# Two-layer transformer with four attention branches, gated merge and FFN

A Trainium2 kernel in Tile, and a series of changes to it. Each change is traced through the code, then its result is given.

The kernel runs two layers over 512 tokens of width 1024, with activations held as eight [128 features, 512 tokens] chunks, and ends in a final norm written to `outT`. Weights arrive by sync-queue DMA in [128, 1024] blocks; `load_unit` splits each into F32R high and low parts, and every weight product is three matmuls into a PSUM bank. `Norm.add` squares each chunk on the scalar engine and collects the squares in `acc`; `rstd` sums them over features into `vps` with a column of ones, takes the inverse root by Newton steps, and spreads it over all partitions in `rb`. Four branches of softmax or retention heads are gated and summed into `merged`, then projected by `w_out` and followed by a convolved, Silu-gated feed-forward. Tiles come from tagged pools with a fixed number of slots, and the framework derives waits from which instructions write and read each tile.

## The inputs

The reference program's inputs, by name, type and shape:

~~~text
x: float32 [1, 512, 1024]
attn_norm: float32 [2, 1024]
w_in: float32 [2, 1024, 9420]
forget_bias: float32 [2, 8]
ret_norm: float32 [2, 512]
attn_sinks: float32 [2, 8]
w_branch: float32 [2, 4, 512, 1024]
w_out: float32 [2, 1024, 1024]
ffn_norm: float32 [2, 1024]
w_up: float32 [2, 1024, 5632]
conv_w: float32 [2, 3, 5632]
conv_b: float32 [2, 5632]
w_down: float32 [2, 2816, 1024]
final_norm: float32 [1024]
~~~

## The kernel

This version passes the check below.

~~~python
from contextlib import ExitStack
import numpy as np
import concourse.bass as bass
import concourse.tile as tile
from concourse import mybir
F32 = mybir.dt.float32
F32R = mybir.dt.float32r
I32 = mybir.dt.int32
BF16 = mybir.dt.bfloat16
AF = mybir.ActivationFunctionType
OP = mybir.AluOpType
AX = mybir.AxisListType
PSUM = bass.MemoryType.PSUM
P = 128
S = 512
DM = 1024
NCH = DM // P
DEPTH = 2
DFF = 2816
NF = DFF // P
HD = 64
TOPK = 128
EPS = 1e-6
NEG = -1.0e30
BIG = 3.0e38
_SIZES = (512, 512, 512, 8, 512, 64, 64, 256, 64, 4,
          512, 512, 512, 512, 512, 128, 128, 4096)
_NAMES = ("qA", "kA", "vA", "fA", "qB", "kB", "vB", "qI", "kI", "wI",
          "qC", "kC", "vC", "gC", "qD", "kD", "vD", "gates")
COL = dict(zip(_NAMES, np.concatenate([[0], np.cumsum(_SIZES)[:-1]]).tolist()))
_CST = (("ident", 128), ("ones", 128), ("mask", 128), ("band", 256),
        ("cos", 512), ("sin", 512), ("tri", 128), ("gk", 32), ("ge", 32), ("blk", 2))
CST = {}
_o = 0
for _n, _w in _CST:
    CST[_n] = (_o, _o + _w)
    _o += _w
NCST = _o
PRM = {"ga": (0, 8), "gf": (8, 16), "gr": (16, 20), "conv": (20, 20 + 44 * 4)}
NPRM = 20 + 44 * 4
def _main_order():
    o = [("V", "vA", 0), ("V", "vA", 1), ("M", 0), ("V", "vA", 2), ("M", 1), ("V", "vA", 3)]
    o += [("T2", "kB", "kI"), ("T", "qI", 0), ("T", "qI", 1)]
    for p in range(4):
        o += [("T", "qA", p), ("T", "kA", p)]
    o += [("T", "kD", 0)] + [("T", "qD", p) for p in range(4)]
    o += [("V", "vC", i) for i in range(4)]
    for p in range(4):
        o += [("T", "qC", p), ("T", "kC", p), ("T", "gC", p)]
    o += [("T", "qB", p) for p in range(4)]
    o += [("G", b, j) for b in range(4) for j in range(8)]
    return o
MAIN = _main_order()
MIDX = {u: i for i, u in enumerate(MAIN)}
NMAIN = len(MAIN)
NBIG = 13
LAG = 2
def hybrid_kernel(tc, xT, w_main, w_br, w_out, w_up, w_dn, prm, sinks, fbias,
                  gfin, cst_d, outT, depth=DEPTH):
    nc = tc.nc
    es = ExitStack()
    with es:
        cp = es.enter_context(tc.tile_pool(name="const", bufs=1))
        pp = es.enter_context(tc.tile_pool(name="psum", bufs=1, space=PSUM))
        hp = es.enter_context(tc.tile_pool(name="h", bufs=1))
        wp = es.enter_context(tc.tile_pool(name="w", bufs=1))
        dp = es.enter_context(tc.tile_pool(name="dram", bufs=1, space=bass.MemoryType.DRAM))
        xd = dp.tile([NCH, P, S], F32, name="xd", tag="xd", bufs=1)
        cst = cp.tile([P, NCST], F32, name="cst")
        def C(name):
            a, b = CST[name]
            return cst[:, a:b]
        def pad(pool, nbytes):
            t = pool.tile([P, nbytes // 4], F32, name=f"pad{len(pads)}", tag=f"pad{len(pads)}", bufs=1)
            nc.gpsimd.memset(t, 0.0)
            pads.append(t)
        pads = []
        pad(cp, 96)
        identb = cp.tile([P, P], BF16, name="identb")
        maskb = cp.tile([P, P], BF16, name="maskb")
        p23 = cp.tile([P, 2, S], F32R, name="p23")
        prm_t = [cp.tile([P, NPRM], F32, name=f"prm{l}", tag="prm", bufs=2) for l in range(depth)]
        snk_t = [cp.tile([P, 16], F32, name=f"snk{l}", tag="snk", bufs=2) for l in range(depth)]
        fb_t = [cp.tile([8, 1], F32, name=f"fb{l}", tag="fb", bufs=2) for l in range(depth)]
        gfin_t = cp.tile([P, NCH], F32, name="gfin")
        onet = cp.tile([P, 1], F32, name="onet")
        nc.gpsimd.memset(onet, 1.0)
        pad(cp, 64)
        def bank(tag="mm", bufs=3, name="mm"):
            return pp.tile([P, S], F32, name=name, tag=tag, bufs=bufs)
        def sbank():
            return bank("sc", 2, "sc")
        def mm(out, lhsT, rhs, start, stop):
            return nc.tensor.matmul(out, lhsT, rhs, start=start, stop=stop, skip_group_check=True)
        chain = {}
        def behind(ins, other):
            tc.add_manual_dep(ins.ins, other.ins.name, mybir.DependencyInfo(
                mybir.DependencyClass.NoSync, mybir.DependencyReason.DATA), reason="behind")
        def ordered(key, emit):
            if key in chain:
                with tc.issue_after(chain[key]):
                    i = emit()
            else:
                i = emit()
            chain[key] = i.ins
            return i
        def fetch(src, parts=1):
            w = wp.tile([P, 1024], F32, name="w", tag="w", bufs=2)
            n = 1024 // parts
            for i in range(parts):
                nc.sync.dma_start(w[:, i * n:i * n + n], src[:, i * n:i * n + n])
                yield w
            while True:
                yield w
        def load_unit(src, fetched=None):
            w = next(fetched or fetch(src))
            wh = wp.tile([P, 1024], F32R, name="wh", tag="wh", bufs=3)
            wl = wp.tile([P, 1024], F32R, name="wl", tag="wl", bufs=3)
            for i in range(2):
                s = slice(512 * i, 512 * i + 512)
                nc.scalar.activation(wh[:, s], w[:, s], AF.Copy)
                nc.vector.tensor_sub(wl[:, s], w[:, s], wh[:, s].bitcast(F32))
            return wh, wl
        def mm3(out, wh, wl, xh, xl, first, last):
            mm(out, wl, xh, first, False)
            mm(out, wh, xl, False, False)
            mm(out, wh, xh, False, last)
        def rsqrt(pool, v, shape, cols=slice(None)):
            v = v[:, cols]
            t = pool.tile(shape, F32, name="rt", tag="rt", bufs=2)[:, cols]
            y_ = pool.tile(shape, F32, name="ry", tag="ry", bufs=2)
            y = y_[:, cols]
            nc.vector.tensor_scalar(t.bitcast(I32), v.bitcast(I32), 1, None, OP.logical_shift_right)
            nc.vector.tensor_scalar(y.bitcast(I32), t.bitcast(I32), -1.0, float(0x5F3759DF),
                                    OP.mult, OP.add)
            for _ in range(3):
                nc.vector.tensor_mul(t, y, y)
                nc.vector.scalar_tensor_tensor(t, t, -0.5, v, OP.mult, OP.mult)
                nc.vector.scalar_tensor_tensor(y, t, 1.5, y, OP.add, OP.mult)
            return y_
        class Norm:
            def __init__(self, pool, g, split=True):
                self.pool, self.g, self.split = pool, g, split
                self.xs, self.acc, self.hh, self.hl = [], [], [], []
            def operand(self, j):
                a = hp.tile([P, S], F32R, name=f"hh{j}", tag=f"hh{j}", bufs=1)
                b = hp.tile([P, S], F32R, name=f"hl{j}", tag=f"hl{j}", bufs=1)
                return a, b
            def add(self, x, cols=slice(0, S)):
                if cols.start:
                    nc.scalar.activation(self.acc[1][:, cols], x[:, cols], AF.Square)
                    return
                j = len(self.xs)
                g = self.g[:, j:j + 1]
                self.xs.append(x)
                if self.split:
                    a, b = self.operand(j)
                    nc.scalar.activation(a, x, AF.Copy, scale=g)
                    nc.vector.scalar_tensor_tensor(b, x, g, a.bitcast(F32), OP.mult, OP.subtract)
                    self.hh.append(a)
                    self.hl.append(b)
                s = self.pool.tile([P, S], F32, name="sq", tag="sq", bufs=3)
                nc.scalar.activation(s[:, cols], x[:, cols], AF.Square)
                if 0 < j < NCH - 1:
                    nc.vector.tensor_add(s, self.acc.pop(), s)
                self.acc.append(s)
            def rstd(self, t0=0, t1=4):
                pool, ts = self.pool, range(t0, t1)
                vps = sbank()
                for i, s in enumerate(self.acc):
                    for t in ts:
                        mm(vps[:, t:t + 1], s[:, t * P:(t + 1) * P], C("ones")[:, 0:1],
                           i == 0 and t == t0, i == 1)
                v = pool.tile([P, 4], F32, name="nv", tag="nv", bufs=2)
                nc.vector.tensor_scalar(v[:, t0:t1], vps[:, t0:t1], 1.0 / DM, EPS, OP.mult, OP.add)
                r = rsqrt(cp, v, [P, 4], slice(t0, t1))
                dg = pool.tile([P, S], F32, name="dg", tag="sq", bufs=3)
                rb = sbank()
                for t in ts:
                    nc.vector.tensor_scalar_mul(dg[:, t * P:(t + 1) * P], C("ident"), r[:, t:t + 1])
                    nc.tensor.matmul(rb[:, t * P:(t + 1) * P], C("ones"), dg[:, t * P:(t + 1) * P],
                                     start=True, stop=True)
                return r, rb
            def normed(self, rb):
                hh, hl = [], []
                for j, x in enumerate(self.xs):
                    f = self.pool.tile([P, S], F32, name="hf", tag="hf", bufs=2)
                    nc.vector.scalar_tensor_tensor(f, x, self.g[:, j:j + 1], rb, OP.mult, OP.mult)
                    a, b = self.operand(j)
                    nc.scalar.activation(a, f, AF.Copy)
                    nc.vector.tensor_sub(b, f, a.bitcast(F32))
                    hh.append(a)
                    hl.append(b)
                return hh, hl
        def params(l):
            pr = prm_t[l]
            return {k: pr[:, a:b] for k, (a, b) in PRM.items()}
        xpool_cm = tc.tile_pool(name="x0", bufs=1, reuse_waits="tile", side="right")
        xpool = xpool_cm.__enter__()
        nc.sync.dma_start(prm_t[0][:, 0:8], prm[0][:, 0:8])
        norm = Norm(xpool, params(0)["ga"])
        def load_x(j):
            t = xpool.tile([P, S], F32, name=f"x{j}")
            nc.sync.dma_start(t, xT[j])
            return t
        units = []
        for u in range(2):
            f = fetch(w_main[0, u], 2)
            xs = []
            for i in range(2):
                next(f)
                xs.append(load_x(2 * u + i))
            units.append(load_unit(None, f))
            for x in xs:
                norm.add(x)
        units.append(load_unit(w_main[0, 2]))
        norm.add(load_x(4))
        units.append(load_unit(w_main[0, 3]))
        nc.sync.dma_start(cst[:, 0:256], cst_d[:, 0:256])
        for j in range(5, NCH):
            norm.add(load_x(j))
        zero = xpool.tile([P, 2, P], F32, name="zero", tag="hf", bufs=2)
        nc.gpsimd.memset(zero, 0.0)
        nc.scalar.activation(p23[:, :, 0:P], zero, AF.Copy)
        for l in range(depth):
            pr = params(l)
            cv = pr["conv"].rearrange("p (t k) -> p t k", k=4)
            snk, nsnk = snk_t[l][:, 0:8], snk_t[l][:, 8:16]
            def unit(key):
                return load_unit(w_main[l, MIDX[key]])
            def proj_T(key):
                wh, wl = unit(key)
                ps = bank()
                for j in range(NCH):
                    sl = slice(j * P, (j + 1) * P)
                    mm3(ps, wh[:, sl], wl[:, sl], hh[j], hl[j], j == 0, j == NCH - 1)
                return ps
            def nat(out, c, wh, wl, j, t, first, last):
                ts = slice(t * P, (t + 1) * P)
                mm(out, hh[j][:, ts], wl[:, c], first, False)
                mm(out, hl[j][:, ts], wh[:, c], False, False)
                mm(out, hh[j][:, ts], wh[:, c], False, last)
            def nat_banks():
                return [bank(), bank(), bank(), bank("pv", 1, "pvn")]
            for u in range(len(units), 6):
                units.append(load_unit(w_main[l, u]))
            if l == 0:
                nc.sync.dma_start(cst[:, 256:], cst_d[:, 256:])
                for i in range(depth):
                    nc.sync.dma_start(prm_t[i][:, 8:], prm[i][:, 8:])
                    if i:
                        nc.sync.dma_start(prm_t[i][:, 0:8], prm[i][:, 0:8])
                    nc.sync.dma_start(snk_t[i][:, 0:8], sinks[i:i + 1, :].to_broadcast([P, 8]))
                    nc.sync.dma_start(fb_t[i], fbias[i])
                    nc.vector.tensor_scalar_mul(snk_t[i][:, 8:16], snk_t[i][:, 0:8], -1.0)
                nc.sync.dma_start(gfin_t, gfin)
                nc.scalar.activation(identb, C("ident"), AF.Copy)
                nc.scalar.activation(maskb, C("mask"), AF.Copy)
            hh, hl = norm.hh, norm.hl
            vA_ps = nat_banks()
            mis_ps = [bank("tp", 2, "tp") for _ in range(2)]
            mis = [mis_ps[t // 2][:, (t % 2) * 256:(t % 2) * 256 + 256] for t in range(4)]
            def vA_chunk(j):
                c = slice((j % 2) * 512, (j % 2) * 512 + 512)
                for t in range(4):
                    nat(vA_ps[t], c, *units[(0, 1, 3, 5)[j // 2]], j, t, j == 0, j == NCH - 1)
            def mis_chunk(j):
                c = slice((j % 4) * 256, (j % 4) * 256 + 256)
                for t in range(4):
                    nat(mis[t], c, *units[(2, 4)[j // 4]], j, t, j == 0 and t % 2 == 0, j == NCH - 1)
            for j in range(4):
                vA_chunk(j)
            for j in range(4):
                mis_chunk(j)
            r1, rb = norm.rstd()
            for j in range(4, NCH):
                vA_chunk(j)
                mis_chunk(j)
            mg_cm = tc.tile_pool(name=f"mg{l}", bufs=1, reuse_waits="tile")
            mg = mg_cm.__enter__()
            def vsplit(dst, src, scale=1.0):
                s3 = src.rearrange("p (h e) -> p h e", e=HD)
                nc.scalar.activation(dst[:, :, 0:HD], s3, AF.Copy, scale=scale)
                nc.vector.scalar_tensor_tensor(dst[:, :, HD:P], s3, scale, dst[:, :, 0:HD].bitcast(F32),
                                               OP.mult, OP.subtract)
            vA = []
            for t in range(4):
                v = mg.tile([P, 8, P], F32R, name=f"vA{t}", tag=f"m{t}", bufs=1)
                vsplit(v, vA_ps[t], r1[:, t:t + 1])
                vA.append(v)
            vD = mg.tile([P, 4, 2, P], F32R, name="vD")
            vB = mg.tile([P, 4, 1, P], F32R, name="vB")
            wI = mg.tile([P, 4, 4], F32, name="wI")
            fN = mg.tile([P, 4, 8], F32, name="fN")
            pad(mg, 64)
            for t in range(4):
                r = r1[:, t:t + 1]
                nc.vector.tensor_scalar(wI[:, t], mis[t][:, 192:196], r, 1.0 / 16.0, OP.mult, OP.mult)
                nc.scalar.activation(fN[:, t], mis[t][:, 224:232], AF.Copy, scale=r)
                vsplit(vD[:, t], mis[t][:, 0:128], r)
                vsplit(vB[:, t], mis[t][:, 128:192], r)
            hh, hl = norm.normed(rb)
            xpool_cm.__exit__(None, None, None)
            bg_cm = tc.tile_pool(name=f"bg{l}", bufs=1, reuse_waits="tile")
            bg = bg_cm.__enter__()
            att_cm = tc.tile_pool(name=f"att{l}", bufs=1, reuse_waits="tile")
            ap = att_cm.__enter__()
            merged = []
            def half(hd):
                a = (hd % 2) * 64
                return slice(a, a + 64), slice(64 - a, 128 - a)
            def big(name, shape):
                return bg.tile(shape, F32R, name=name, tag="big", bufs=NBIG)
            def stack(src, scale):
                pair = big("st", [P, 2, S])
                for i in range(2):
                    own, oth = half(i)
                    nc.scalar.activation(pair[own, i], src[own], AF.Copy, scale=scale)
                    nc.vector.scalar_tensor_tensor(pair[oth, i], src[own], scale,
                                                   pair[own, i].bitcast(F32), OP.mult, OP.subtract)
                return pair[:, 0], pair[:, 1]
            def dup(src, hd, scale=1.0):
                own, oth = half(hd)
                t = big("dup", [P, 2, S])
                nc.scalar.activation(t[own, 0], src[own], AF.Copy, scale=scale)
                nc.vector.scalar_tensor_tensor(t[own, 1], src[own], scale, t[own, 0].bitcast(F32),
                                               OP.mult, OP.subtract)
                nc.sync.dma_start(t[oth].bitcast(F32), t[own].bitcast(F32))
                return t
            def tmp(name, rows=P):
                return ap.tile([rows, S], F32, name=name, tag="tmp", bufs=4)
            def rope(ps):
                z = tmp("z")
                nc.scalar.activation(z, ps, AF.Copy)
                zs = tmp("zs")
                for q in range(4):
                    nc.sync.dma_start(zs[32 * q:32 * q + 32], z[32 * (q ^ 1):32 * (q ^ 1) + 32])
                nc.vector.tensor_mul(z, z, C("cos"))
                nc.vector.tensor_mul(zs, zs, C("sin"))
                nc.vector.tensor_add(z, z, zs)
                return z
            def pt_tiles(widths):
                return [ap.tile([P, 2, widths[k]], F32R, name=f"pt{k}", tag=f"pt{k}", bufs=1)
                        for k in range(2)] + [p23]
            def split_pt(pt, src, g, n):
                o = P if g == 2 else 0
                nc.scalar.activation(pt[:, 0, o:o + n], src[:, :n], AF.Copy)
                return nc.vector.tensor_sub(pt[:, 1, o:o + n], src[:, :n], pt[:, 0, o:o + n].bitcast(F32))
            def pv_step(pv, pt, vt, g, band, lo):
                for kb in ((g,) if g < 2 else (3, 2)):
                    q0 = min(kb, 2) * P
                    q1 = min(q0 + 256, S) if band else S
                    o = 256 if kb == 2 else 0
                    for u in range(2):
                        i = ordered("tp", lambda: mm(pv[:, q0:q1], vt(kb), pt[g][:, u, o:o + q1 - q0],
                                                     kb == 0 and u == 0, kb == 2 and u == 1))
                        if u == 0:
                            behind(i, lo[-1])
            def fold(pv, dst):
                t = tmp("yt", 64)
                nc.scalar.activation(t, pv[64:128], AF.Copy)
                nc.vector.tensor_add(dst, pv[0:64], t)
            def new_yf():
                return ap.tile([P, S], F32, name="yf", tag="yf", bufs=4)
            def softmax_head(qst, kd, bias, vt, dst, band=False, causal=False, sink=None):
                nm = ap.tile([P, 4], F32, name="nm", tag="nm", bufs=4)
                sm = ap.tile([P, 8], F32, name="sm", tag="sm", bufs=4)
                ps = []
                for qb in range(4):
                    k0 = max(0, qb - 1) if band else 0
                    n = (qb + 1 - k0) * P
                    w = max(n, 256)
                    sc = sbank()
                    qs = qst[:, qb * P:(qb + 1) * P]
                    ordered("sc", lambda: mm(sc[:, :w], qs, kd[:, 0, k0 * P:k0 * P + w], True, False))
                    mm(sc[:, :w], qs, kd[:, 1, k0 * P:k0 * P + w], False, not causal)
                    if causal:
                        mm(sc[:, n - P:n], identb, maskb, False, True)
                    p = ap.tile([P, n], F32, name=f"p{qb}", tag=f"p{qb}", bufs=2)
                    ordered("p", lambda: nc.vector.tensor_tensor_reduce(
                        p, sc[:, :n], bias(qb, n), scale=-1.0,
                        scalar=(BIG if sink is None else nsnk[:, sink:sink + 1]),
                        op0=OP.add, op1=OP.min, accum_out=nm[:, qb:qb + 1]))
                    nc.scalar.activation(p, p, AF.Exp, bias=nm[:, qb:qb + 1], scale=-1.0,
                                         accum_out=sm[:, qb:qb + 1])
                    ps.append(p)
                if sink is not None:
                    nc.scalar.activation(sm[:, 4:8], nm, AF.Exp, bias=snk[:, sink:sink + 1])
                    nc.vector.tensor_add(sm[:, 0:4], sm[:, 0:4], sm[:, 4:8])
                r = ap.tile([P, 4], F32, name="rc", tag="rc", bufs=4)
                nc.vector.reciprocal(r, sm[:, 0:4])
                for qb in range(4):
                    nc.vector.tensor_scalar_mul(ps[qb], ps[qb], r[:, qb:qb + 1])
                pt = pt_tiles([256, 256] if band else [512, 384])
                lo = []
                for g in range(3):
                    tp = bank("tp", 2, "tp")
                    n = 0
                    for kb in ((g,) if g < 2 else (3, 2)):
                        for qb in range(kb, min(kb + 2, 4) if band else 4):
                            k0 = max(0, qb - 1) if band else 0
                            ordered("tp", lambda: nc.tensor.transpose(
                                tp[:, n:n + P], ps[qb][:, (kb - k0) * P:(kb - k0 + 1) * P], C("ident")))
                            n += P
                    lo.append(split_pt(pt[g], tp, g, n))
                    if g == 0:
                        pv = bank("pv", 1, "pv")
                    else:
                        pv_step(pv, pt, vt, g - 1, band, lo)
                pv_step(pv, pt, vt, 2, band, lo)
                fold(pv, dst)
            def branch(b, yfs, first, weave):
                ths, ys = [], []
                def gate(j):
                    gp = proj_T(("G", b, j))
                    th = ap.tile([P, S], F32, name="th", tag="th", bufs=4)
                    nc.scalar.activation(th, gp, AF.Tanh, scale=0.5)
                    ths.append(th)
                for j in range(LAG):
                    gate(j)
                for c in range(4):
                    y = big("y", [P, 2, S])
                    nc.scalar.activation(y[:, 0], yfs[c], AF.Copy)
                    nc.vector.tensor_sub(y[:, 1], yfs[c], y[:, 0].bitcast(F32))
                    ys.append(y)
                for j in range(NCH):
                    if j % 2 == 0:
                        next(weave, None)
                        for i in range(j + LAG, min(j + LAG + 2, NCH)):
                            gate(i)
                        wh, wl = load_unit(w_br[l, b, j // 2])
                    bp = bank()
                    for c in range(4):
                        sl = slice(((j % 2) * 4 + c) * P, ((j % 2) * 4 + c + 1) * P)
                        mm3(bp, wh[:, sl], wl[:, sl], ys[c][:, 0], ys[c][:, 1], c == 0, c == 3)
                    if first:
                        if j % 2 == 0:
                            mp = mg.tile([P, 2, S], F32, name=f"mg{j}", tag=f"m{j // 2}", bufs=1)
                        merged.append(mp[:, j % 2])
                        nc.vector.scalar_tensor_tensor(merged[j], ths[j], 1.0, bp, OP.add, OP.mult)
                    else:
                        nc.vector.scalar_tensor_tensor(ths[j], ths[j], 1.0, bp, OP.add, OP.mult)
                        nc.vector.tensor_add(merged[j], merged[j], ths[j])
                for _ in weave:
                    pass
            fps = bank("tp", 2, "tp")
            for t in range(4):
                nc.tensor.transpose(fps[0:8, t * P:(t + 1) * P], fN[:, t], C("ident"))
            zf = tmp("zf", 8)
            ef = tmp("ef", 8)
            nc.vector.tensor_scalar_add(zf, fps[0:8], fb_t[l])
            nc.scalar.activation(ef, zf, AF.Abs)
            nc.scalar.activation(ef, ef, AF.Exp, scale=-1.0)
            nc.scalar.activation(ef, ef, AF.Ln, bias=onet[0:8])
            nc.vector.scalar_tensor_tensor(zf, zf, 0.0, ef, OP.min, OP.subtract)
            nc.vector.tensor_scalar_mul(zf, zf, -1.0)
            nc.vector.tensor_tensor_scan(ef, onet[0:8].to_broadcast([8, S]), zf, 0.0, OP.mult, OP.add)
            fd = dp.tile([8, S], F32, name="fd", tag="fd", bufs=2)
            nc.sync.dma_start(fd, ef)
            kBI = rope(proj_T(("T2", "kB", "kI")))
            kBd = dup(kBI, 0)
            kId = dup(kBI, 1)
            qIs = []
            for p in range(2):
                z = rope(proj_T(("T", "qI", p)))
                qIs += stack(z, 1.0)
            score = {}
            for qb in (3, 2, 1):
                n = (qb + 1) * P
                acc = ap.tile([P, n], F32, name=f"ix{qb}", tag=f"ix{qb}", bufs=1)
                for h in range(4):
                    sc = sbank()
                    qs = qIs[h][:, qb * P:(qb + 1) * P]
                    ordered("sc", lambda: mm(sc[:, :n], qs, kId[:, 0, :n], True, False))
                    mm(sc[:, :n], qs, kId[:, 1, :n], False, True)
                    r = tmp("rl")
                    nc.scalar.activation(r[:, :n], sc[:, :n], AF.Relu)
                    if h == 0:
                        nc.vector.tensor_scalar_mul(acc, r[:, :n], wI[:, qb, 0:1])
                    else:
                        nc.vector.scalar_tensor_tensor(acc, r[:, :n], wI[:, qb, h:h + 1], acc,
                                                       OP.mult, OP.add)
                nc.vector.tensor_add(acc[:, n - P:], acc[:, n - P:], C("mask"))
                score[qb] = acc
            def selection():
                for qb in (3, 2, 1):
                    work = score[qb]
                    for _ in range(TOPK // 8):
                        m8 = ap.tile([P, 8], F32, name="m8", tag="m8", bufs=3)
                        nc.vector.max(m8, work)
                        nc.vector.match_replace(out=work, in_to_replace=m8, in_values=work,
                                                imm_value=-BIG)
                    nc.vector.tensor_scalar(work, work, -2.0e38, NEG, OP.is_gt, OP.mult)
            def ahead(prep):
                nxt = prep(0)
                for p in range(4):
                    cur, nxt = nxt, prep(p + 1) if p < 3 else None
                    yield cur
            def A_prep(p):
                qs = stack(proj_T(("T", "qA", p)), 0.125)
                kp = proj_T(("T", "kA", p))
                return qs, [dup(kp, 0), dup(kp, 1)]
            yA = []
            for p, (qs, ks) in enumerate(ahead(A_prep)):
                yf = new_yf()
                yA.append(yf)
                for i in range(2):
                    hd = 2 * p + i
                    fb = ap.tile([P, S], F32, name="fbc", tag="fb", bufs=2)
                    nc.sync.dma_start(fb, fd[hd:hd + 1, :].to_broadcast([P, S]))
                    softmax_head(qs[i], ks[i], lambda qb, n: fb[:, :n], lambda kb: vA[kb][:, hd],
                                 yf[64 * i:64 * i + 64], causal=True)
            kz = rope(proj_T(("T", "kD", 0)))
            kD = [dup(kz, 0), dup(kz, 1)]
            yD, yB, yC = [], [], []
            def D_prep(p):
                return stack(rope(proj_T(("T", "qD", p))), 0.125)
            def D_pairs():
                for p, qs in enumerate(ahead(D_prep)):
                    yf = new_yf()
                    yD.append(yf)
                    for i in range(2):
                        hd = 2 * p + i
                        softmax_head(qs[i], kD[hd // 4],
                                     lambda qb, n: C("band")[:, P:256] if qb == 0 else C("band"),
                                     lambda kb: vD[:, kb, hd // 4], yf[64 * i:64 * i + 64],
                                     band=True, sink=hd)
                    yield
            def B_pairs():
                selection()
                for qs in ahead(lambda p: stack(rope(proj_T(("T", "qB", p))), 0.125)):
                    yf = new_yf()
                    yB.append(yf)
                    for i in range(2):
                        softmax_head(qs[i], kBd, lambda qb, n: C("mask") if qb == 0 else score[qb],
                                     lambda kb: vB[:, kb, 0], yf[64 * i:64 * i + 64])
                    yield
            ge = C("ge").rearrange("p (t h) -> p t h", h=8)
            def C_values():
                vps = nat_banks()
                ws = [unit(("V", "vC", i)) for i in range(4)]
                order = [(j, t) for j in range(6) for t in range(4)]
                order += [(j, t) for t in range(4) for j in (6, 7)]
                for j, t in order:
                    c = slice((j % 2) * 512, (j % 2) * 512 + 512)
                    nat(vps[t], c, *ws[j // 2], j, t, j == 0, j == NCH - 1)
                vC = []
                for t in range(4):
                    v = big("v", [P, 8, P])
                    s3 = vps[t].rearrange("p (h e) -> p h e", e=HD)
                    su = ap.tile([P, 8], F32, name="su", tag="su", bufs=2)
                    nc.vector.tensor_reduce(su, s3, AX.X, OP.add)
                    c = tmp("vc").rearrange("p (h e) -> p h e", e=HD)
                    nc.vector.scalar_tensor_tensor(c, su[:, :, None].to_broadcast([P, 8, HD]), -1.0 / HD,
                                                   s3, OP.mult, OP.add)
                    nc.vector.tensor_mul(
                        c, c, C("gk")[:, 8 * t:8 * t + 8][:, :, None].to_broadcast([P, 8, HD]))
                    nc.scalar.activation(v[:, :, 0:HD], c, AF.Copy)
                    nc.vector.tensor_sub(v[:, :, HD:P], c, v[:, :, 0:HD].bitcast(F32))
                    vC.append(v)
                return vC
            def C_prep(p):
                zq = rope(proj_T(("T", "qC", p)))
                qd = [dup(zq, 0), dup(zq, 1)]
                ks = stack(rope(proj_T(("T", "kC", p))), 0.125)
                return qd, ks
            rms = {}
            def norm1(p):
                s = tmp("sqc")
                nc.scalar.activation(s, yC[p], AF.Square)
                vp = bank("tp", 2, "tp")
                for t in range(4):
                    ordered("tp", lambda: mm(vp[:, 2 * t:2 * t + 2], s[:, t * P:(t + 1) * P],
                                             C("blk"), True, True))
                va = ap.tile([P, 4, 2], F32, name="va", tag="va", bufs=2)
                nc.vector.scalar_tensor_tensor(va, vp[:, 0:8].rearrange("p (t h) -> p t h", h=2),
                                               1.0 / HD, ge[:, :, 2 * p:2 * p + 2], OP.mult, OP.add)
                rs = rsqrt(ap, va, [P, 4, 2])
                m = ap.tile([P, S], F32, name="rbm", tag="rbm", bufs=1)
                nc.vector.tensor_copy(m.rearrange("p (t h e) -> p t h e", h=2, e=HD),
                                      rs[:, :, :, None].to_broadcast([P, 4, 2, HD]))
                rms[p] = m
            def norm2(p):
                gp = proj_T(("T", "gC", p))
                th = tmp("th")
                nc.scalar.activation(th, gp, AF.Tanh, scale=0.5)
                sg = tmp("sg")
                nc.vector.scalar_tensor_tensor(sg, th, 1.0, gp, OP.add, OP.mult)
                rp = bank("tp", 2, "tp")
                for t in range(4):
                    ordered("tp", lambda: nc.tensor.transpose(
                        rp[:, t * P:(t + 1) * P], rms[p][:, t * P:(t + 1) * P], C("ident")))
                nc.vector.scalar_tensor_tensor(sg, sg, 0.5, rp, OP.mult, OP.mult)
                nc.vector.scalar_tensor_tensor(yC[p], yC[p], pr["gr"][:, p:p + 1], sg, OP.mult, OP.mult)
            def C_pairs(vC):
                for p, (qd, ks) in enumerate(ahead(C_prep)):
                    yf = new_yf()
                    yC.append(yf)
                    for i in range(2):
                        hd = 2 * p + i
                        pt = pt_tiles([512, 384])
                        vt, lo = (lambda b: vC[b][:, hd]), []
                        for g in range(3):
                            sc = sbank()
                            for kb in ((g,) if g < 2 else (3, 2)):
                                q0 = min(kb, 2) * P
                                o = sc[:, 256:] if kb == 2 else sc[:, :S - q0]
                                kk = ks[i][:, kb * P:(kb + 1) * P]
                                ordered("sc", lambda: mm(o, kk, qd[i][:, 0, q0:], kb != 2, False))
                                mm(o, kk, qd[i][:, 1, q0:], False, kb != 3)
                            if g < 2:
                                d, n = sc[:, :P], S - g * P
                                nc.vector.tensor_mul(d, d, C("tri"))
                            else:
                                d, n = sc[:, P:3 * P].rearrange("p (b q) -> p b q", q=P), 3 * P
                                nc.vector.tensor_mul(d, d, C("tri")[:, None, :].to_broadcast([P, 2, P]))
                            lo.append(split_pt(pt[g], sc[:, P:] if g == 2 else sc, g, n))
                            if g == 0:
                                pv = bank("pv", 1, "pv")
                            else:
                                pv_step(pv, pt, vt, g - 1, False, lo)
                        pv_step(pv, pt, vt, 2, False, lo)
                        fold(pv, yf[64 * i:64 * i + 64])
                        if p:
                            (norm2 if i else norm1)(p - 1)
                    yield
                norm1(3)
                norm2(3)
            dg = D_pairs()
            next(dg)
            branch(0, yA, True, dg)
            cg = C_pairs(C_values())
            branch(3, yD, False, cg)
            branch(2, yC, False, B_pairs())
            branch(1, yB, False, iter(()))
            att_cm.__exit__(None, None, None)
            mhl = []
            for j in range(NCH):
                t = big("mhl", [P, 2, S])
                nc.scalar.activation(t[:, 0], merged[j], AF.Copy, scale=0.5)
                nc.vector.scalar_tensor_tensor(t[:, 1], merged[j], 0.5, t[:, 0].bitcast(F32),
                                               OP.mult, OP.subtract)
                mhl.append(t)
            xpool_cm = tc.tile_pool(name=f"x{l + 1}", bufs=1, reuse_waits="tile", side="right")
            xpool = xpool_cm.__enter__()
            norm = Norm(xpool, pr["gf"])
            xsrc = xT if l == 0 else xd
            for j in range(NCH):
                wh, wl = load_unit(w_out[l, j])
                x = xpool.tile([P, S], F32, name=f"x{j}")
                nc.sync.dma_start(x, xsrc[j])
                ps = bank()
                for c in range(NCH):
                    sl = slice(c * P, (c + 1) * P)
                    mm3(ps, wh[:, sl], wl[:, sl], mhl[c][:, 0], mhl[c][:, 1], c == 0, c == NCH - 1)
                nc.vector.tensor_add(x, x, ps)
                norm.add(x)
            bg_cm.__exit__(None, None, None)
            mg_cm.__exit__(None, None, None)
            r1, rb = norm.rstd()
            rbs = xpool.tile([P, S], F32, name="rbs")
            nc.scalar.activation(rbs, rb, AF.Copy)
            up_units = [load_unit(w_up[l, u]) for u in range(3)]
            first = [bank(), bank(), bank("pv", 1, "up")]
            order = [(u, j) for j in range(4) for u in range(3)]
            order += [(u, j) for u in range(3) for j in range(4, NCH)]
            for u, j in order:
                wh, wl = up_units[u]
                sl = slice(j * P, (j + 1) * P)
                mm3(first[u], wh[:, sl], wl[:, sl], norm.hh[j], norm.hl[j], j == 0, j == NCH - 1)
            xs = norm.xs
            hh, hl = norm.normed(rb)
            last = l == depth - 1
            norm = Norm(xpool, gfin_t if last else params(l + 1)["ga"], split=not last)
            units = []
            with tc.tile_pool(name=f"ffn{l}", bufs=1, reuse_waits="tile") as fp:
                G = []
                def conv(ps, ti):
                    a = fp.tile([P, S], F32, name="cv", tag="cv", bufs=3)
                    nc.scalar.activation(a, ps, AF.Identity, scale=cv[:, ti, 2:3], bias=cv[:, ti, 3:4])
                    nc.vector.scalar_tensor_tensor(a[:, 1:], ps[:, :S - 1], cv[:, ti, 1:2], a[:, 1:],
                                                   OP.mult, OP.add)
                    nc.vector.scalar_tensor_tensor(a[:, 2:], ps[:, :S - 2], cv[:, ti, 0:1], a[:, 2:],
                                                   OP.mult, OP.add)
                    return a
                def up(u):
                    if u < len(first):
                        z = fp.tile([P, S], F32, name="cz", tag="cz", bufs=1)
                        nc.vector.tensor_mul(z, first[u], rbs)
                        return conv(z, u)
                    wh, wl = load_unit(w_up[l, u])
                    ps = bank()
                    for j in range(NCH):
                        sl = slice(j * P, (j + 1) * P)
                        mm3(ps, wh[:, sl], wl[:, sl], hh[j], hl[j], j == 0, j == NCH - 1)
                    return conv(ps, u)
                for c in range(NF):
                    a = up(2 * c)
                    nc.scalar.activation(a, a, AF.Silu)
                    b = up(2 * c + 1)
                    nc.vector.tensor_mul(a, a, b)
                    g = fp.tile([P, 2, S], F32R, name=f"g{c}")
                    nc.scalar.activation(g[:, 0], a, AF.Copy)
                    nc.vector.tensor_sub(g[:, 1], a, g[:, 0].bitcast(F32))
                    G.append(g)
                blocks = {}
                def down(j, cols):
                    ps = bank()
                    for c in range(NF):
                        u, k = divmod(j * NF + c, 8)
                        if u not in blocks:
                            blocks[u] = load_unit(w_dn[l, u])
                        wh, wl = blocks[u]
                        sl = slice(k * P, (k + 1) * P)
                        mm3(ps[:, cols], wh[:, sl], wl[:, sl], G[c][:, 0, cols], G[c][:, 1, cols],
                            c == 0, c == NF - 1)
                    nc.vector.tensor_add(xs[j][:, cols], xs[j][:, cols], ps[:, cols])
                for j in range(NCH - 1 if last else NCH):
                    down(j, slice(0, S))
                    norm.add(xs[j])
                    if not last:
                        nc.sync.dma_start(xd[j], xs[j])
                if last:
                    for h in range(2):
                        cols = slice(h * 256, h * 256 + 256)
                        down(NCH - 1, cols)
                        norm.add(xs[NCH - 1], cols)
                        _, rb = norm.rstd(2 * h, 2 * h + 2)
                        for j in range(NCH):
                            o = xpool.tile([P, 256], F32, name="o", tag="o", bufs=5)
                            nc.vector.scalar_tensor_tensor(o, xs[j][:, cols], gfin_t[:, j:j + 1],
                                                           rb[:, cols], OP.mult, OP.mult)
                            nc.sync.dma_start(outT[j, :, cols], o)
        xpool_cm.__exit__(None, None, None)
def _constants():
    c = np.zeros((P, NCST), np.float32)
    def put(name, a):
        c[:, CST[name][0]:CST[name][1]] = a
    q = np.arange(P)[:, None]
    k = np.arange(P)[None, :]
    put("ident", np.eye(P))
    put("ones", 1.0)
    put("mask", np.where(k <= q, 0.0, NEG))
    j = np.arange(256)[None, :]
    put("band", np.where((j > q) & (j <= q + P), 0.0, NEG))
    half = HD // 2
    inv = (np.float32(1.0) / (np.float32(10000.0) **
                              (np.arange(half, dtype=np.float32) * np.float32(2.0) / np.float32(HD))))
    ang = (np.arange(S, dtype=np.float32)[None, :] * inv.astype(np.float32)[:, None]).astype(np.float32)
    cos = np.tile(np.cos(ang.astype(np.float64)), (4, 1))
    sin = np.tile(np.sin(ang.astype(np.float64)), (4, 1))
    sgn = np.tile(np.repeat([-1.0, 1.0], half), 2)[:, None]
    put("cos", cos)
    put("sin", sin * sgn)
    put("tri", (q <= k).astype(np.float32))
    put("blk", (np.arange(P)[:, None] // HD == np.arange(2)[None, :]).astype(np.float32))
    lg = np.log1p(-2.0 ** (-5.0 - np.arange(8)))[None, None, :]
    t = (np.arange(4)[None, :] * P + np.arange(P)[:, None])[:, :, None]
    put("gk", np.exp(-lg * t).reshape(P, 32))
    put("ge", (EPS * np.exp(-2 * lg * t)).reshape(P, 32))
    return c
def _layout(inputs):
    f = {k: np.asarray(v) for k, v in inputs.items()}
    w_in = f["w_in"]
    def block(w):
        return w.reshape(-1, P, w.shape[-1]).transpose(1, 0, 2).reshape(P, -1)
    main = np.zeros((DEPTH, NMAIN, P, 1024), np.float32)
    for l in range(DEPTH):
        w = w_in[l]
        mis = np.zeros((DM, 256), np.float32)
        for o, n, m in ((0, "vD", 128), (128, "vB", 64), (192, "wI", 4), (224, "fA", 8)):
            mis[:, o:o + m] = w[:, COL[n]:COL[n] + m]
        for i, u in enumerate(MAIN):
            if u[0] == "T":
                a = COL[u[1]] + u[2] * P
                main[l, i] = block(w[:, a:a + P])
            elif u[0] == "T2":
                main[l, i] = block(np.concatenate(
                    [w[:, COL[n]:COL[n] + HD] for n in u[1:]], axis=1))
            elif u[0] == "G":
                a = COL["gates"] + u[1] * DM + u[2] * P
                main[l, i] = block(w[:, a:a + P])
            elif u[0] == "V":
                a = COL[u[1]]
                main[l, i] = block(w[u[2] * 256:(u[2] + 1) * 256, a:a + 512])
            else:
                main[l, i] = block(mis[u[1] * 512:(u[1] + 1) * 512])
    wb = f["w_branch"].reshape(DEPTH, 4, 4, P, 4, 2, P)
    wb = wb.transpose(0, 1, 4, 3, 5, 2, 6).reshape(DEPTH, 4, 4, P, 1024)
    wo = f["w_out"].reshape(DEPTH, NCH, P, NCH, P).transpose(0, 3, 2, 1, 4).reshape(DEPTH, NCH, P, 1024)
    wu = f["w_up"].reshape(DEPTH, NCH, P, 2, NF, P).transpose(0, 4, 3, 2, 1, 5)
    wu = wu.reshape(DEPTH, 2 * NF, P, 1024)
    wd = f["w_down"].reshape(DEPTH, NF, P, NCH, P).transpose(0, 3, 1, 2, 4)
    wd = wd.reshape(DEPTH, NF, 8, P, P).transpose(0, 1, 3, 2, 4).reshape(DEPTH, NF, P, 1024)
    prm = np.zeros((DEPTH, P, NPRM), np.float32)
    def cols(a):
        return a.reshape(DEPTH, -1, P).transpose(0, 2, 1)
    prm[:, :, 0:8] = cols(f["attn_norm"])
    prm[:, :, 8:16] = cols(f["ffn_norm"])
    prm[:, :, 16:20] = cols(f["ret_norm"])
    cw = np.concatenate([f["conv_w"], f["conv_b"][:, None, :]], axis=1)
    cw = cw.reshape(DEPTH, 4, 2, NF, P).transpose(0, 4, 3, 2, 1)
    prm[:, :, 20:] = cw.reshape(DEPTH, P, 44 * 4)
    c = _constants()
    return {
        "xT": f["x"][0].T.reshape(NCH, P, S),
        "w_main": main, "w_br": wb, "w_out": wo, "w_up": wu, "w_dn": wd, "prm": prm,
        "sinks": f["attn_sinks"], "fbias": f["forget_bias"][:, :, None],
        "gfin": f["final_norm"].reshape(NCH, P).T, "cst_d": c,
    }
def kernel(**inputs):
    import concourse.bacc as bacc
    from concourse.bass_utils import run_bass_kernel_spmd
    nc = bacc.Bacc("TRN2", target_bir_lowering=False, num_devices=1)
    arrays, args = {}, {}
    for name, a in _layout(inputs).items():
        a = np.ascontiguousarray(a)
        arrays["in_" + name] = a
        args[name] = nc.dram_tensor("in_" + name, a.shape, mybir.dt.from_np(a.dtype),
                                    kind="ExternalInput").ap()
    args["outT"] = nc.dram_tensor("outT", (NCH, P, S), F32, kind="ExternalOutput").ap()
    with tile.TileContext(nc) as tc:
        hybrid_kernel(tc, **args)
    r = run_bass_kernel_spmd(nc, [arrays], core_ids=[0])
    return np.ascontiguousarray(r.results[0]["outT"].reshape(DM, S).T)[None]
~~~

## The check

Each version is built for the chip and then run in the instruction-level simulator with its race detector on. The run must end, and the outputs must be finite and agree with the reference within bounds. A version can fail by a data race (a PSUM bank conflict among them), a semaphore race, a deadlock, NaN or inf, wrong values, a read of memory that it has not written, or a refusal by the build. The simulator fills memory that was never written with NaN and refuses most reads of bytes that still belong to an earlier tile. Tile gives a tile its slot at its first write; tiles of one tag take their slots in the order in which the code first writes them, while other ready work may be reordered; a deadlock over slots is found when the kernel is built.

## Change 1, to the kernel above

~~~diff
--- before.py
+++ after.py
@@ -174,12 +174,10 @@
                 v = pool.tile([P, 4], F32, name="nv", tag="nv", bufs=2)
                 nc.vector.tensor_scalar(v[:, t0:t1], vps[:, t0:t1], 1.0 / DM, EPS, OP.mult, OP.add)
                 r = rsqrt(cp, v, [P, 4], slice(t0, t1))
-                dg = pool.tile([P, S], F32, name="dg", tag="sq", bufs=3)
                 rb = sbank()
                 for t in ts:
-                    nc.vector.tensor_scalar_mul(dg[:, t * P:(t + 1) * P], C("ident"), r[:, t:t + 1])
-                    nc.tensor.matmul(rb[:, t * P:(t + 1) * P], C("ones"), dg[:, t * P:(t + 1) * P],
-                                     start=True, stop=True)
+                    nc.tensor.matmul(rb[:, t * P:(t + 1) * P], r[:, t:t + 1].to_broadcast([P, P]),
+                                     C("ident"), start=True, stop=True)
                 return r, rb
             def normed(self, rb):
                 hh, hl = [], []
~~~

The change drops the `dg` tile and builds `rb` from matmuls with a broadcast column of `r` as stationary operand and `ident` as moving operand. Two things are to be checked: whether each product puts `r` of token n in column n of every partition of `rb`, and whether the stride-0 operand `r[:, t:t + 1].to_broadcast([P, P])` is legal and reads only written columns.

A matmul computes the stationary operand transposed times the moving operand. The stationary operand has element [k, m] equal to `r[k, t]` for every m, and `C("ident")` has [k, n] equal to 1 only for k = n. Output [m, n] is therefore the sum over k of r[k, t] times ident[k, n], which is r[n, t]. Row k of column t in `r` is token 128t + k, so column n of block t holds that token's factor in all 128 partitions. The products are by 1 and 0, so no other token enters.

The operand keeps partitions as dim 0 and turns the free dimension into step 0, count 128. It names one written fp32 element per partition 128 times and never leaves the row. `rsqrt` writes `y_[:, cols]` with `cols` equal to `slice(t0, t1)`, and the loop reads only t in `range(t0, t1)`: columns 0 to 3 in the full call, and two columns per half of the final norm. The matmuls wait on the Newton step that writes `r`. Each block has its own 128 columns of `rb`, so the four `start=True` products leave one another's data in place.

Verdict: it passes the check.

Result: the version passed the check.

## Change 2, on top of change 1

~~~diff
--- before.py
+++ after.py
@@ -54,6 +54,7 @@
 MIDX = {u: i for i, u in enumerate(MAIN)}
 NMAIN = len(MAIN)
 NBIG = 13
+NWARM = 10
 LAG = 2
 def hybrid_kernel(tc, xT, w_main, w_br, w_out, w_up, w_dn, prm, sinks, fbias,
                   gfin, cst_d, outT, depth=DEPTH):
@@ -161,7 +162,7 @@
                     self.hl.append(b)
                 s = self.pool.tile([P, S], F32, name="sq", tag="sq", bufs=3)
                 nc.scalar.activation(s[:, cols], x[:, cols], AF.Square)
-                if 0 < j < NCH - 1:
+                if 0 < j < (NCH if self.split else NCH - 1):
                     nc.vector.tensor_add(s, self.acc.pop(), s)
                 self.acc.append(s)
             def rstd(self, t0=0, t1=4):
@@ -170,7 +171,7 @@
                 for i, s in enumerate(self.acc):
                     for t in ts:
                         mm(vps[:, t:t + 1], s[:, t * P:(t + 1) * P], C("ones")[:, 0:1],
-                           i == 0 and t == t0, i == 1)
+                           i == 0 and t == t0, i == len(self.acc) - 1)
                 v = pool.tile([P, 4], F32, name="nv", tag="nv", bufs=2)
                 nc.vector.tensor_scalar(v[:, t0:t1], vps[:, t0:t1], 1.0 / DM, EPS, OP.mult, OP.add)
                 r = rsqrt(cp, v, [P, 4], slice(t0, t1))
~~~

The change folds the last square of a split norm into the single `acc` tile, derives the `vps` stop flag from `len(self.acc)`, and defines an unused `NWARM`. Two things are to be checked: whether the `vps` group starts and stops correctly for either length of `self.acc`, and whether the unsplit final norm still has the `self.acc[1]` that `add` writes for its second half.

For a split norm the test becomes `0 < j < NCH`, so j = 7 is also summed and `self.acc` holds one tile; its square covers all 512 columns, so the `tensor_add` reads only written data. Then i is 0 only, and `len(self.acc) - 1` is 0. The t = 0 matmul carries start, and all four carry stop. By the Trainium skill (PSUM — Partial Sum Buffer), start clears the written bits of the whole bank, so t = 1 to 3 find them clear and overwrite. For two tiles, i = 0 opens the bank the same way, and i = 1 finds its columns' bits set, adds, and carries stop.

The final norm is built with `split=not last`, which is False, so its bound stays `NCH - 1`, and j = 7 fails 7 < 7. The first-half call has `cols.start` 0 and appends the new tile as `acc[1]`, squared in columns 0 to 255, which is all that `rstd(0, 2)` reads. The second-half call writes `self.acc[1][:, cols]` for columns 256 to 511 before `rstd(2, 4)`. `NWARM` is read nowhere.

Verdict: it passes the check.

Result: the version passed the check.

## Change 3, on top of change 2

~~~diff
--- before.py
+++ after.py
@@ -194,6 +194,11 @@
         def params(l):
             pr = prm_t[l]
             return {k: pr[:, a:b] for k, (a, b) in PRM.items()}
+        wz = hp.tile([P, S], BF16, name="wz", tag="hh7", bufs=1)
+        nc.vector.memset(wz, 0.0)
+        dummy = sbank()
+        for _ in range(NWARM):
+            mm(dummy, wz[:, 0:P], wz, True, True)
         xpool_cm = tc.tile_pool(name="x0", bufs=1, reuse_waits="tile", side="right")
         xpool = xpool_cm.__enter__()
         nc.sync.dma_start(prm_t[0][:, 0:8], prm[0][:, 0:8])
@@ -719,6 +724,8 @@
                     norm.add(xs[j])
                     if not last:
                         nc.sync.dma_start(xd[j], xs[j])
+                    else:
+                        nc.scalar.activation(xs[j], xs[j], AF.Copy, scale=gfin_t[:, j:j + 1])
                 if last:
                     for h in range(2):
                         cols = slice(h * 256, h * 256 + 256)
~~~

The change issues `NWARM` matmuls on a zeroed `wz` at the start and, in the last layer, scales each `xs[j]` of the full-width loop in place by its `gfin_t` column. Two things are to be checked: whether each element of `outT` receives the `gfin_t` gain exactly once, and whether `wz` gives up the `hh7` slot before `operand` first writes its own tile there.

In the last layer the loop `for j in range(NCH - 1 if last else NCH)` runs j = 0 to 6. After `norm.add(xs[j])`, the new `nc.scalar.activation(xs[j], xs[j], AF.Copy, scale=gfin_t[:, j:j + 1])` replaces all 512 columns of the chunk by chunk times gain. The output loop still runs `nc.vector.scalar_tensor_tensor(o, xs[j][:, cols], gfin_t[:, j:j + 1],` with `rb[:, cols], OP.mult, OP.mult)`, which multiplies by the same column again. Chunks 0 to 6, features 0 to 895, therefore reach `outT` with the gain squared. Chunk 7 is finished inside the h loop, is never scaled in place, and gets the gain once. The sum of squares is not disturbed, because `Square` reads each chunk before the scaling writes it, so `rb` is right and cannot cancel the extra factor.

`wz` is written by one memset and read by 10 matmuls, all ahead of `operand(7)`. Tag `hh7` has one slot, and the first write of the operand waits for those readers. That place holds. The final values of chunks 0 to 6 are wrong wherever the gain is neither 0 nor 1 and the normed value is not 0.

Verdict: it gives wrong values.

Result: the version gave wrong values.

~~~text
output 0 (1, 512, 1024): relative error 6.116e+00 (under 2e-2 is asked for); farthest at (0, 371, 319): 318.2002258300781 for 39.616973876953125
~~~

## Change 4, on top of change 2

~~~diff
--- before.py
+++ after.py
@@ -194,6 +194,11 @@
         def params(l):
             pr = prm_t[l]
             return {k: pr[:, a:b] for k, (a, b) in PRM.items()}
+        wz = hp.tile([P, S], BF16, name="wz", tag="hh7", bufs=1)
+        nc.vector.memset(wz, 0.0)
+        dummy = sbank()
+        for _ in range(NWARM):
+            mm(dummy, wz[:, 0:P], wz, True, True)
         xpool_cm = tc.tile_pool(name="x0", bufs=1, reuse_waits="tile", side="right")
         xpool = xpool_cm.__enter__()
         nc.sync.dma_start(prm_t[0][:, 0:8], prm[0][:, 0:8])
~~~

The change zeroes a bf16 tile `wz` under tag `hh7` and issues `NWARM` matmuls from it into a bank `dummy` before the first loads. Two things are to be checked: whether `wz` gives up the `hh7` slot before `operand` first writes its own tile there, and whether the never-read `dummy` returns its `sc` bank with nothing of it reaching a later sum.

`wz` is the first tile written under tag `hh7`, which has `bufs=1`; the memset writes all 128 by 512 elements. Its only readers are the `NWARM` = 10 matmuls, which use `wz[:, 0:P]` as weights and `wz` as moving operand. `operand(7)` first writes its own `hh7` tile during `norm.add` of chunk 7, later in the code. That write waits for the slot, and the slot waits only for the 10 matmuls, which need nothing but the memset and a bank. No circle arises, and no warm-up matmul can read operand data.

`dummy` is one of two `sc` banks: 512 fp32 columns, 2 KiB. Having no reader, it is released after its tenth matmul. The first `rstd` takes `vps` and `rb` from the same tag, and neither is needed by the warm-up, so the bank comes back. The products are all zero. The first matmul into `vps` carries start, as does each block of `rb`, so what the warm-up left in a bank is overwritten and enters no sum.

Verdict: it passes the check.

Result: the version passed the check.

## Change 5, on top of change 2

~~~diff
--- before.py
+++ after.py
@@ -194,6 +194,11 @@
         def params(l):
             pr = prm_t[l]
             return {k: pr[:, a:b] for k, (a, b) in PRM.items()}
+        wz = hp.tile([P, S], BF16, name="wz", tag="hh7", bufs=1)
+        nc.vector.memset(wz, 0.0)
+        dummy = sbank()
+        for _ in range(NWARM):
+            mm(dummy, wz[:, 0:P], wz, True, True)
         xpool_cm = tc.tile_pool(name="x0", bufs=1, reuse_waits="tile", side="right")
         xpool = xpool_cm.__enter__()
         nc.sync.dma_start(prm_t[0][:, 0:8], prm[0][:, 0:8])
@@ -719,6 +724,8 @@
                     norm.add(xs[j])
                     if not last:
                         nc.sync.dma_start(xd[j], xs[j])
+                    else:
+                        nc.scalar.activation(xs[j], xs[j], AF.Copy, scale=gfin_t[:, j:j + 1])
                 if last:
                     for h in range(2):
                         cols = slice(h * 256, h * 256 + 256)
@@ -727,8 +734,17 @@
                         _, rb = norm.rstd(2 * h, 2 * h + 2)
                         for j in range(NCH):
                             o = xpool.tile([P, 256], F32, name="o", tag="o", bufs=5)
-                            nc.vector.scalar_tensor_tensor(o, xs[j][:, cols], gfin_t[:, j:j + 1],
-                                                           rb[:, cols], OP.mult, OP.mult)
+                            if j < NCH - 1:
+                                if j == 0:
+                                    rs = xpool.tile([P, 256], F32, name="rs", tag="sq", bufs=3)
+                                    nc.scalar.activation(rs, rb[:, cols], AF.Copy)
+                                if j in (1, 4, 6):
+                                    nc.gpsimd.tensor_mul(o, xs[j][:, cols], rs)
+                                else:
+                                    nc.vector.tensor_mul(o, xs[j][:, cols], rb[:, cols])
+                            else:
+                                nc.vector.scalar_tensor_tensor(o, xs[j][:, cols], gfin_t[:, j:j + 1],
+                                                               rb[:, cols], OP.mult, OP.mult)
                             nc.sync.dma_start(outT[j, :, cols], o)
         xpool_cm.__exit__(None, None, None)
 def _constants():
~~~

The change adds warm-up matmuls on `wz`, scales finished `xs[j]` in place by `gfin_t`, and splits the final multiplies between vector and gpsimd, the latter through a copy `rs`. Two things are to be checked: whether a slot of tag `sq` is free for `rs` in both halves beside the live `acc` tiles, and whether each element of `outT` receives the `gfin_t` gain exactly once.

Tag `sq` has three slots. The final norm is unsplit, so after chunk 7 `self.acc` holds two tiles: the sum over chunks 0 to 6, and chunk 7's square. The final norm's earlier squares were last read by a `tensor_add`, so the third slot is free for the h = 0 `rs`. In h = 1, `rs` is first written after `rstd(2, 4)`, whose `vps` matmuls are the last readers of both `acc` tiles; the first `rs` is last read by the gpsimd multiplies of h = 0. None of these waits on the new `rs`, so a slot comes free. The Copy writes all 256 columns that gpsimd reads, from SBUF.

The in-place Copy scales chunks j = 0 to 6 once over 512 columns, after `Square` has read them. Their outputs use `nc.gpsimd.tensor_mul(o, xs[j][:, cols], rs)` for j = 1, 4, 6 and `nc.vector.tensor_mul(o, xs[j][:, cols], rb[:, cols])` for j = 0, 2, 3, 5, neither with `gfin_t`. Chunk 7 is not scaled in place and takes the gain in its `scalar_tensor_tensor`. The warm-up's zero products enter no sum.

Verdict: it passes the check.

Result: the version passed the check.

## Change 6, to the kernel above

~~~diff
--- before.py
+++ after.py
@@ -720,6 +720,8 @@
                     norm.add(xs[j])
                     if not last:
                         nc.sync.dma_start(xd[j], xs[j])
+                    else:
+                        nc.scalar.activation(xs[j], xs[j], AF.Copy, scale=gfin_t[:, j:j + 1])
                 if last:
                     for h in range(2):
                         cols = slice(h * 256, h * 256 + 256)
~~~

The change makes the last layer scale each finished `xs[j]` of the full-width loop in place by its `gfin_t` column, after `norm.add`. Two things are to be checked: whether each element of `outT` receives the `gfin_t` gain exactly once, and whether the `Square` in `norm.add` reads `xs[j]` before the in-place scaling changes it.

The last layer's loop `for j in range(NCH - 1 if last else NCH)` covers j = 0 to 6. Its new `else:` arm runs `nc.scalar.activation(xs[j], xs[j], AF.Copy, scale=gfin_t[:, j:j + 1])`, so each of those chunks already holds residual times gain in all 512 columns. The h loop that follows is untouched: for every j it computes `o` from `xs[j][:, cols]`, `gfin_t[:, j:j + 1]` and `rb[:, cols]` with `OP.mult, OP.mult`. For j = 0 to 6 the gain column enters twice, so features 0 to 895 of `outT` carry its square. Chunk 7 is completed by `down(NCH - 1, cols)` outside that loop and carries the gain once.

`norm.add(xs[j])` stands before the scaling. Its `Square` reads `xs[j]` and the Copy writes the same tile, both on the scalar engine, and the write is ordered behind the read. The squares are thus of the unscaled residual and `rb` is the proper factor, with nothing in it to divide out the second gain. The outputs of chunks 0 to 6 are wrong wherever a gain is neither 0 nor 1 and the normed value is not 0.

Verdict: it gives wrong values.

Result: the version gave wrong values.

~~~text
output 0 (1, 512, 1024): relative error 6.116e+00 (under 2e-2 is asked for); farthest at (0, 371, 319): 318.20013427734375 for 39.616973876953125
~~~

## Change 7, to the kernel above

~~~diff
--- before.py
+++ after.py
@@ -161,7 +161,7 @@
                     self.hl.append(b)
                 s = self.pool.tile([P, S], F32, name="sq", tag="sq", bufs=3)
                 nc.scalar.activation(s[:, cols], x[:, cols], AF.Square)
-                if 0 < j < NCH - 1:
+                if 0 < j < (NCH if self.split else NCH - 1):
                     nc.vector.tensor_add(s, self.acc.pop(), s)
                 self.acc.append(s)
             def rstd(self, t0=0, t1=4):
@@ -668,8 +668,7 @@
                 wh, wl = up_units[u]
                 sl = slice(j * P, (j + 1) * P)
                 mm3(first[u], wh[:, sl], wl[:, sl], norm.hh[j], norm.hl[j], j == 0, j == NCH - 1)
-            xs = norm.xs
-            hh, hl = norm.normed(rb)
+            xs, hh, hl = norm.xs, norm.hh, norm.hl
             last = l == depth - 1
             norm = Norm(xpool, gfin_t if last else params(l + 1)["ga"], split=not last)
             units = []
@@ -685,15 +684,16 @@
                     return a
                 def up(u):
                     if u < len(first):
-                        z = fp.tile([P, S], F32, name="cz", tag="cz", bufs=1)
-                        nc.vector.tensor_mul(z, first[u], rbs)
-                        return conv(z, u)
-                    wh, wl = load_unit(w_up[l, u])
-                    ps = bank()
-                    for j in range(NCH):
-                        sl = slice(j * P, (j + 1) * P)
-                        mm3(ps, wh[:, sl], wl[:, sl], hh[j], hl[j], j == 0, j == NCH - 1)
-                    return conv(ps, u)
+                        ps = first[u]
+                    else:
+                        wh, wl = load_unit(w_up[l, u])
+                        ps = bank()
+                        for j in range(NCH):
+                            sl = slice(j * P, (j + 1) * P)
+                            mm3(ps, wh[:, sl], wl[:, sl], hh[j], hl[j], j == 0, j == NCH - 1)
+                    z = fp.tile([P, S], F32, name="cz", tag="cz", bufs=2)
+                    nc.vector.tensor_mul(z, ps, rbs)
+                    return conv(z, u)
                 for c in range(NF):
                     a = up(2 * c)
                     nc.scalar.activation(a, a, AF.Silu)
~~~

The change folds a split norm's last square into one `acc` tile and feeds all up projections the un-normalised `norm.hh` and `norm.hl`, multiplying each result by `rbs`. Two things are to be checked: whether `vps` is complete and readable when the stop test `i == 1` meets a one-tile `self.acc`, and whether every up projection receives the `rbs` factor exactly once before `conv`.

For a split norm the test is now `0 < j < NCH`, so `self.acc` ends with one tile and `i == 1` is never true. Four matmuls go into `vps`: t = 0 with start, which clears the bank's written bits, and t = 1 to 3, which find them clear and overwrite. Each column gets its whole sum from one matmul. The Trainium skill (PSUM — Partial Sum Buffer) states that the last flag has no observable effect and that a synchronised read inside a group is allowed; `mm` passes `skip_group_check=True`, and the `tensor_scalar` on `vps` waits for its writers. The unsplit norm keeps two tiles.

`norm.hh` and `norm.hl` hold gain times x, without the token factor. Both arms of `up` now take `ps` from them and meet at `nc.vector.tensor_mul(z, ps, rbs)` before `conv(z, u)`, once for each u from 0 to 43. `rbs` holds token n's factor in column n of every partition, and the contraction runs over features, so scaling output column n equals scaling that token's inputs.

Verdict: it passes the check.

Result: the version passed the check.

## Change 8, on top of change 7

~~~diff
--- before.py
+++ after.py
@@ -668,7 +668,8 @@
                 wh, wl = up_units[u]
                 sl = slice(j * P, (j + 1) * P)
                 mm3(first[u], wh[:, sl], wl[:, sl], norm.hh[j], norm.hl[j], j == 0, j == NCH - 1)
-            xs, hh, hl = norm.xs, norm.hh, norm.hl
+            xs = norm.xs
+            hh, hl = norm.normed(rb)
             last = l == depth - 1
             norm = Norm(xpool, gfin_t if last else params(l + 1)["ga"], split=not last)
             units = []
~~~

The change takes `hh` and `hl` for the later up projections from `norm.normed(rb)` again instead of reusing `norm.hh` and `norm.hl`. Two things are to be checked: whether every up projection, with `up` multiplying by `rbs`, receives the normalising factor exactly once, and whether `normed` rewrites the `hh` and `hl` slots only after the matmuls into `first` have read them.

`up` multiplies every `ps` by `rbs`. Units 0 to 2 were projected from un-normalised tiles, but units 3 to 43 now read `normed` tiles that already carry `rb`, so 41 of 44 get the factor twice: a fault of values. The slot place holds: each `hh` and `hl` tag has one slot, and the new first write waits for the `first` matmuls, issued earlier.

What is met before any value is space. `normed` draws `hf` from the norm's pool, `bufs=2` of 2 KiB. In the last layer pool `x2` then holds 16 KiB of chunks, 6 of `sq`, 4 of `hf`, 2 of `rbs` and 5 of `o`: 33 KiB. Pool `ffn1` needs 22 tiles `g` of 4 KiB, 6 of `cv` and 4 of `cz`: 98 KiB. Pools `h` and `w` take 32 KiB each, and `cst`, `p23`, `prm`, `identb` and `maskb` alone take 13.3 KiB. That totals 208.3 KiB, while the Trainium skill (SBUF — State Buffer) leaves 224 less 16, or 208, per partition. `ffn1` cannot be placed, so the build stops and nothing runs.

Verdict: the build refuses it.

Result: the version was refused by the build.

~~~text
ValueError: Not enough space for pool "ffn1" with 98 kb per partition, max_allocated=0 in MemoryType.SB. There was 96.90625 kb per partition left
  Pool allocated at kernel.py:676
  line 824, in kernel: hybrid_kernel(tc, **args)
  line 62, in hybrid_kernel: with es:
~~~
